# A change to a kernel

A Trainium2 kernel in Tile. Each change is traced through the code before it is run; then its result is given, and at the end why.

## The inputs

From the reference program:

~~~python
D_MODEL = 1024
BATCH = 1
SEQ = 256
DEPTH = 2
CTX_LEN = 256
GRID_W = 64
GLA_HEADS = 4
GLA_KEY = D_MODEL // 2
GLA_VAL = D_MODEL
GLA_DK = GLA_KEY // GLA_HEADS
GLA_DV = GLA_VAL // GLA_HEADS
GLA_GATE_RANK = 16
GLA_TAU = 16.0
GLA_CHUNK = 64
MLA_HEADS = D_MODEL // 128
MLA_Q_RANK = 3 * D_MODEL // 8
MLA_KV_RANK = D_MODEL // 4
MLA_NOPE = 128
MLA_ROPE = 64
MLA_V = 128
MLA_SCALE = (MLA_NOPE + MLA_ROPE) ** -0.5
ROPE_F = MLA_ROPE // 4
ROPE_BASE = 10000.0
Q_BLOCK = 128
CONV_CH = D_MODEL
CONV_WIDTH = 31
D_FF = 128 * ((8 * D_MODEL // 3 + 127) // 128)
FFN_CONV_WIDTH = 3
DN_ALPHA = (2.0 * DEPTH) ** 0.25
DN_BETA = (8.0 * DEPTH) ** -0.25
NORM_EPS = 1e-6
IN_SPLITS = (GLA_KEY, GLA_KEY, GLA_VAL, GLA_VAL, GLA_GATE_RANK, GLA_GATE_RANK,
             MLA_Q_RANK, MLA_KV_RANK, MLA_ROPE, 2 * CONV_CH, 3 * D_MODEL)
N_IN = sum(IN_SPLITS)
N_MIXERS = 4
HEAD_DIM = 64
N_HEADS = D_MODEL // HEAD_DIM
ROT_DIM = HEAD_DIM // 4
ROPE_THETA = 500000.0
N_HEADS_DIL = 8
def setup_inputs(seed=0):
    out = dict(first_inputs(seed))
    for name, value in second_inputs(seed + 1).items():
        if name != "x":
            out[name + "_2"] = value
    return out
def setup_inputs(seed=0):
    import zlib
    import numpy as np
    out = dict(_drawn_inputs(seed))
    spreads = {}
    factors = {'ctx': 7.696,
     'c_ctx': 4.781,
     'b_ada': 5.178,
     'b_in': 8.0,
     'gla_wa_f': 8.0,
     'gla_ba_f': 8.0,
     'gla_wa_b': 8.0,
     'gla_ba_b': 8.0,
     'gla_norm_g': 8.0,
     'mla_q_norm': 8.0,
     'mla_kv_norm': 8.0,
     'mla_wuq': 8.0,
     'mla_wukv': 3.214,
     'mla_wo': 2.933,
     'conv_db': 8.0,
     'conv_ln_g': 8.0,
     'conv_ln_b': 8.0,
     'ffn_db': 8.0,
     'g_ple_2': 7.563}
    for name, (base, spread) in spreads.items():
        noise = np.random.default_rng([zlib.crc32(name.encode()), seed]).standard_normal(out[name].shape)
        drawn = base * np.exp(spread * noise) if base else spread * noise
        out[name] = __import__('jax').numpy.asarray(drawn.astype(out[name].dtype))
    for name, factor in factors.items():
        out[name] = (out[name] * factor).astype(out[name].dtype)
    return out
~~~

## The kernel

This version passes the check below. Parts that the changes do not touch are left out, as marked.

~~~python
from contextlib import ExitStack
from fractions import Fraction
import numpy as np
import concourse.bass as bass
from concourse import mybir
F32 = mybir.dt.float32
F32R = mybir.dt.float32r
BF16 = mybir.dt.bfloat16
I32 = mybir.dt.int32
U8 = mybir.dt.uint8
ALU = mybir.AluOpType
AF = mybir.ActivationFunctionType
AX = mybir.AxisListType
PSUM = bass.MemoryType.PSUM
P = 128
D = 1024
NK = 8
TX = 256
T2 = 512
ALPHA = 4.0 ** 0.25
EPS = 1e-6
MLA_SCALE = 192.0 ** -0.5
FFC = 22
NEG = -1.0e30
CQ, CK, CV, CR = 0, 512, 1024, 2048
CAF, CAB, CMQ, CMKV, CMKR, CCONV, CGATE = 3072, 3088, 3104, 3488, 3744, 3808, 5856
def _fm(v):
    return np.asarray(v).reshape(-1, P).T
def _ws(w, width):
    k, m = w.shape
    return w.reshape(k // P, P, m // width, width).transpose(2, 1, 0, 3).reshape(m // width, P, -1)
def _as(w, kper, width):
    k, n = w.shape
    a = w.reshape(k // (P * kper), kper, P, n // width, width)
    return a.transpose(3, 0, 2, 1, 4).reshape(-1, P, kper * width)
def _pairs(a, b):
    k = a.shape[0]
    return np.stack([a.reshape(k, -1, P), b.reshape(k, -1, P)], axis=2).reshape(k, -1)
def _small(s):
    b = s["b_in"]
    kr = b[CMKR:CMKR + 64]
    af = np.zeros(P, np.float32)
    af[:32] = b[CAF:CAF + 32]
    items = [
        ("b_conv", _fm(b[CCONV:CCONV + 2048])),
        ("b_q", _fm(b[CQ:CQ + 512])),
        ("b_k", _fm(b[CK:CK + 512])),
        ("b_r", _fm(b[CR:CR + 1024])),
        ("b_af", af[:, None]),
        ("b_mla", np.concatenate([_fm(b[CMQ:CMQ + 384]), _fm(b[CMKV:CMKV + 256]), np.concatenate([kr, kr])[:, None]], axis=1)),
        ("b_gate", _fm(b[CGATE:CGATE + 3072])),
        ("dw", s["conv_dw"].reshape(31, 8, P).transpose(2, 1, 0).reshape(P, -1)),
        ("db", _fm(s["conv_db"])),
        ("cg", _fm(s["conv_ln_g"])),
        ("cb", _fm(s["conv_ln_b"])),
        ("glag", _fm(s["gla_norm_g"])),
        ("mqg", _fm(s["mla_q_norm"])),
        ("mkg", _fm(s["mla_kv_norm"])),
        ("l1g", _fm(s["ln1_g"])),
        ("l1b", _fm(s["ln1_b"])),
        ("l2g", _fm(s["ln2_g"])),
        ("l2b", _fm(s["ln2_b"])),
        ("fdw", s["ffn_dw"].reshape(3, 44, P).transpose(2, 1, 0).reshape(P, -1)),
        ("fdb", _fm(s["ffn_db"])),
    ]
    off, n = {}, 0
    for name, a in items:
        off[name] = n
        n += a.shape[1]
    return np.concatenate([a for _, a in items], axis=1), off
_SMALL = {"b_in": (8928,), "conv_dw": (31, 1024), "conv_db": (1024,), "conv_ln_g": (1024,), "conv_ln_b": (1024,),
          "gla_norm_g": (1024,), "mla_q_norm": (384,), "mla_kv_norm": (256,), "ln1_g": (1024,), "ln1_b": (1024,),
          "ln2_g": (1024,), "ln2_b": (1024,), "ffn_dw": (3, 5632), "ffn_db": (5632,)}
_, OFF = _small({k: np.zeros(v, np.float32) for k, v in _SMALL.items()})
G2 = ["g_mix_pre", "g_mix_post", "g_ffn_pre", "g_ffn_post", "g_ple"]
def _consts():
# ... lines 77 to 79 left out
    for h in range(2):
        for ax in range(2):
            for f in range(16):
                i0 = h * 64 + ax * 32 + f
                pa[i0 + 16, i0] = -1.0
                pa[i0, i0 + 16] = 1.0
    pd = np.zeros((P, P), np.float32)
    for h in range(2):
        for f in range(8):
            i0 = h * 64 + f
            pd[i0 + 8, i0] = -1.0
            pd[i0, i0 + 8] = 1.0
    c["k_perm"] = np.concatenate([pa, pd], axis=1)
    t = np.arange(TX)
    inv = (10000.0 ** (-2.0 * np.arange(16, dtype=np.float32) / 32)).astype(np.float32)
    ang = np.zeros((P, TX), np.float32)
    for p in range(P):
        ax, f = (p % 64) // 32, p % 16
        ang[p] = (t // 64 if ax == 0 else t % 64).astype(np.float32) * inv[f]
    c["k_axial"] = np.concatenate([np.cos(ang), np.sin(ang)], axis=1).astype(np.float32)
    j, i = np.arange(P)[:, None], np.arange(P)[None, :]
    m = np.zeros((P, 7, P), np.float32)
    for lv in range(7):
        s = 1 << lv
        m[:, lv] = (j // (2 * s) == i // (2 * s)) & (j // s != i // s)
    c["k_lmask"] = m.reshape(P, -1)
    c["k_tri"] = np.concatenate([np.where(j >= i, -1.0, 0.0), -np.ones((P, P))], axis=1).astype(np.float32)
    c["k_sbm"] = np.concatenate([np.eye(P), np.where(j < i, 0.0, NEG)], axis=1).astype(np.float32)
    dm = np.full((P, 2, 3, TX), NEG)
    for qc in range(2):
        q = qc * P + np.arange(P)[:, None]
        s = np.arange(TX)[None, :]
        for g, dil in enumerate((1, 4, 16)):
            ok = (s <= q) & ((q - s) % dil == 0) & ((q - s) // dil <= 128)
            dm[:, qc, g][ok] = 0.0
    c["k_dmask"] = dm.reshape(P, -1).astype(np.float32)
    fr = (np.float32(500000.0) ** (-np.arange(0, 16, 2, dtype=np.float32) / np.float32(16))).astype(np.float32)
    c["k_freq"] = np.broadcast_to(fr, (P, 8))
    sel = np.zeros((P, 2), np.float32)
    for j in range(0, P, 32):
        sel[j, 0] = sel[j + 1, 1] = 1.0
    c["k_sel"] = sel
    return c
def pack(a):
    o = {}
    f = np.ascontiguousarray
    def put(name, arr):
        o[name] = f(arr)
    put("xT", np.concatenate([a["x"][0].T, a["ctx"][0].T], axis=1).reshape(NK, P, T2))
    put("cT", np.stack([_fm(a["c"][0]), _fm(a["c_ctx"])], axis=2).reshape(P, 16))
    put("ada", np.concatenate([_as(a["w_ada"][l], 4, 256) for l in range(2)]))
    put("bada", np.concatenate([_fm(a["b_ada"][l]) for l in range(2)], axis=1))
    put("small", np.stack([_small({k: a[k][l] for k in _SMALL})[0] for l in range(2)]))
    for l in range(2):
        w = a["w_in"][l]
        put(f"wconv{l}", _ws(_pairs(w[:, CCONV:CCONV + 1024], w[:, CCONV + 1024:CCONV + 2048]), P))
        put(f"wqk{l}", _ws(_pairs(w[:, CQ:CQ + 512], w[:, CK:CK + 512]), P))
        put(f"wv{l}", _as(w[:, CV:CV + 1024], 4, 256))
        put(f"wr{l}", _ws(w[:, CR:CR + 1024], P))
        put(f"waf{l}", _ws(w[:, CAF:CAF + 32], 32))
        kr = w[:, CMKR:CMKR + 64]
        put(f"wmla{l}", _ws(np.concatenate([w[:, CMQ:CMQ + 384], w[:, CMKV:CMKV + 256], kr, kr], axis=1), P))
        put(f"wgate{l}", _ws(w[:, CGATE:CGATE + 3072], P))
        put(f"wo_gla{l}", _ws(a["gla_wo"][l], P))
        put(f"wo_mla{l}", _ws(a["mla_wo"][l], P))
        put(f"wo_conv{l}", _ws(a["conv_wo"][l], P))
        put(f"wout{l}", _ws(a["w_out"][l], P))
        uq = a["mla_wuq"][l].reshape(384, 8, 192)
        put(f"wuqn{l}", _ws(uq[:, :, :128].reshape(384, 1024), P))
        put(f"wuqr{l}", _ws(uq[:, :, 128:].reshape(384, 512), 128))
        ukv = a["mla_wukv"][l].reshape(256, 4, 2, 2, 128).transpose(0, 1, 3, 2, 4)
        put(f"wukv{l}", _ws(ukv.reshape(256, 2048), 512))
        put(f"wup{l}", _ws(_pairs(a["ffn_wup"][l][:, :2816], a["ffn_wup"][l][:, 2816:]), P))
        put(f"wdn{l}", _ws(a["ffn_wdown"][l], P))
        z = np.zeros((33, 2, 512), np.float32)
        z[0:16, 0], z[32, 0] = a["gla_wa_f"][l], a["gla_ba_f"][l]
        z[16:32, 1], z[32, 1] = a["gla_wa_b"][l], a["gla_ba_b"][l]
        put(f"wga{l}", z.reshape(33, 2, 4, P).transpose(2, 0, 1, 3))
        put(f"bv{l}", np.broadcast_to(a["b_in"][l][CV:CV + 1024], (P, 1024)))
    wi = a["w_in_sb_2"][0]
    put("sbqk", _ws(_pairs(wi[:, :1024], wi[:, 1024:2048]), P))
    put("sbv", _as(wi[:, 2048:], 2, 512))
    put("sbo", _ws(a["w_out_sb_2"][0], P))
    wd = a["w_in_dil_2"][0].reshape(1024, 3, 3, 512)
    put("dqk", np.concatenate([_ws(_pairs(wd[:, g, 0], wd[:, g, 1]), P) for g in range(3)]))
    put("dv", np.concatenate([_as(wd[:, g, 2], 2, 512) for g in range(3)]))
    put("dlo", _ws(a["w_out_dil_2"][0], 256))
    for i in range(2):
        put(f"ffi{i}", _ws(a["w_ff_in_2"][i], P))
        put(f"ffo{i}", _ws(a["w_ff_out_2"][i], P))
        put(f"plg{i}", _ws(a["w_ple_gate_2"][i], P))
        put(f"ple{i}", _ws(a["w_ple_2"][i], 512))
    put("pT", np.stack([a["p_2"][i, 0].T.reshape(2, P, TX).transpose(1, 0, 2).reshape(P, 512) for i in range(2)]))
    put("g2", np.concatenate([_fm(a[n + "_2"][i]) for i in range(2) for n in G2], axis=1))
    put("pos", a["positions_2"].astype(np.int32).reshape(2, P).T)
    for k, v in _consts().items():
        put(k, v)
    return o
class Builder:
    HP = 100000
    CAT = ((1, 2), (2, 6))
    AAT = range(8)
    W2 = (4, 4)
    LP = 400
    CPM = 5
    GRP = 3
    GRO = 2
    CONVS = ((0, 1, 1, 1), (1, 1, 1, 1))
    PLB = 3
    ATB = 3
    def __init__(self, tc, I, out, dump=None, upto=None):
        self.tc, self.nc, self.I, self.out = tc, tc.nc, I, out
        self.dumps = dump or {}
        self.upto = upto
        self.n = 0
    def t(self, pool, shape, dt=F32, tag=None, bufs=None):
        self.n += 1
        kw = {}
        if bufs is not None:
            kw["bufs"] = bufs
        return pool.tile(shape, dt, name=f"{tag}_{self.n}", tag=tag, **kw)
    def chunks(self, pool, n, dt, tag, k=NK, bufs=None):
        return [self.t(pool, [P, n], dt, tag, bufs or k) for _ in range(k)]
    marks = None
    def mark(self, name):
        if self.marks is not None:
            self.marks.append((int(self.nc.get_next_instruction_name()[2:]), name))
    def dump(self, name, aps):
        if name in self.dumps:
            for c, ap in enumerate(aps):
                self.nc.gpsimd.dma_start(out=self.dumps[name][:, c, :], in_=ap)
    def tmp(self, n=512, tag="tmp", bufs=2):
        return self.t(self.tp, [P, self.tw], F32, tag, bufs)[:, :n]
    def mmps(self):
        return self.t(self.pmm, [P, 512], F32, "mm")
    def atps(self):
        return self.t(self.pat, [P, 512], F32, "at") if self.pat else self.mmps()
    def bigps(self):
        return self.t(self.pbig, [P, 1024], F32, "big")
    def col(self, n=4):
        return self.t(self.tp, [P, 8], F32, "col", 8)[:, :n]
    def split(self, hi, lo, src):
        self.nc.scalar.copy(out=hi, in_=src)
        self.nc.vector.tensor_tensor(out=lo, in0=src, in1=hi.bitcast(F32), op=ALU.subtract)
    def load(self, ap, width):
        nc = self.nc
        with self.tc.high_priority(self.HP):
            wf = self.t(self.wp, [P, 1024], F32, "wf", self.wb[0])
            nc.sync.dma_start(out=wf[:, :width], in_=ap)
            wh = self.t(self.wp, [P, 1024], F32R, "wh", self.wb[1])
            wl = self.t(self.wp, [P, 1024], F32R, "wl", self.wb[1])
            nc.scalar.copy(out=wh[:, :width], in_=wf[:, :width])
            nc.vector.tensor_tensor(out=wl[:, :width], in0=wf[:, :width], in1=wh[:, :width].bitcast(F32), op=ALU.subtract)
        return wh, wl
    def mm3(self, ps, a, b, first, last):
        mm = self.nc.tensor.matmul
        mm(ps, a[0], b[0], start=first, stop=False)
        mm(ps, a[0], b[1], start=False, stop=False)
        mm(ps, a[1], b[0], start=False, stop=last)
    def ws(self, ap, k, x, c0, c1, width=P, ps=None, k0=0, first=True, last=True):
        w = self.load(ap, k * width)
        m = min(width, P)
        outs = []
        for i in range(max(1, width // P)):
            p = ps if ps is not None else self.mmps()
            for kk in range(k):
                o = kk * width + i * P
                self.mm3(p[:m, : c1 - c0], (w[0][:, o:o + m], w[1][:, o:o + m]),
                         (x[0][k0 + kk][:, c0:c1], x[1][k0 + kk][:, c0:c1]), first and kk == 0, last and kk == k - 1)
            outs.append(p)
        return outs
    def wsg(self, aps, x, c0, c1, k=NK):
        ws = [self.load(ap, k * P) for ap in aps]
        ps = [self.mmps() for _ in aps]
        for kk in range(k):
            for p, w in zip(ps, ws):
                self.mm3(p[:, : c1 - c0], (w[0][:, kk * P:kk * P + P], w[1][:, kk * P:kk * P + P]),
                         (x[0][kk][:, c0:c1], x[1][kk][:, c0:c1]), kk == 0, kk == k - 1)
        return ps
    def wsl(self, aps, x, c0, c1, group):
        group = min(group, self.GRP)
        if group:
            yield from self.wsg(aps[:group], x, c0, c1)
        for ap in aps[group:]:
            yield self.ws(ap, NK, x, c0, c1)[0]
    def as_(self, name, base, nb, x, toks, n=512, kper=2):
        pss = [self.mmps() for _ in toks]
        for b in range(nb):
            w = self.load(self.I[name][base + b], kper * n)
            for ps, tk in zip(pss, toks):
                for kk in range(kper):
                    k = b * kper + kk
                    sl = slice(tk * P, tk * P + P)
                    self.mm3(ps[:, :n], (x[0][k][:, sl], x[1][k][:, sl]),
                             (w[0][:, kk * n:kk * n + n], w[1][:, kk * n:kk * n + n]), k == 0, k == nb * kper - 1)
        return pss
    @staticmethod
    def sub(ap, off, dims):
        return bass.AP(tensor=ap.tensor, offset=ap.offset + off, ap=[ap.ap[0]] + [list(d) for d in dims])
    def pin(self):
        return self.tc.keep_in_program_order(self.nc.scalar.preload_act_table_set("natural_log_exp_and_others"))
    def tokens(self, S, n, ones, ps, o):
        for j in range(n // P):
            self.nc.tensor.matmul(ps[:, o + j:o + j + 1], S[:, j * P:(j + 1) * P], ones, start=True, stop=True)
    def spread(self, cols, n):
        ps = self.atps()
        for j in range(n // P):
            self.nc.tensor.matmul(ps[:, j * P:(j + 1) * P], self.sub(cols, j, [[0, P]]), self.ident, start=True, stop=True)
        return ps
    def rsq(self, v, m):
        r = self.col(m)
        self.nc.gpsimd.tensor_tensor(out=r, in0=v, in1=self.mhalf[:, :m], op=ALU.pow)
        return r
    def rms_cols(self, S, n, ones):
        m = n // P
        ps = self.atps()
        self.tokens(S, n, ones, ps, 0)
        v = self.col(m)
        self.nc.vector.tensor_scalar(out=v, in0=ps[:, :m], scalar1=EPS, scalar2=None, op0=ALU.add)
        return self.rsq(v, m)
    def rms_bc(self, S, n, ones):
        return self.spread(self.rms_cols(S, n, ones), n)
    def sumsq(self, S, c, src, n, sq=None):
        nc = self.nc
        if c == 0:
            nc.scalar.activation(out=S, in_=src, func=AF.Square)
        else:
            sq = self.tmp(n, "sq") if sq is None else sq
            nc.scalar.activation(out=sq, in_=src, func=AF.Square)
            nc.vector.tensor_tensor(out=S, in0=S, in1=sq, op=ALU.add)
    def ln_start(self, pool, n):
        return [self.t(pool, [P, 512], F32, x, 1)[:, :n] for x in ("lnK", "lnS", "lnQ")]
    def ln_chunk(self, st, z, c, n, prev, sq=None):
        nc = self.nc
        K, S, Q = st
        if c == 0:
            ps = self.atps()
            nc.tensor.matmul(ps[:, :n], self.ones128, z, start=True, stop=True)
            nc.scalar.copy(out=K, in_=ps[:, :n])
        nc.vector.tensor_tensor(out=z, in0=z, in1=K, op=ALU.subtract)
        if c == 1:
            nc.vector.tensor_tensor(out=S, in0=prev, in1=z, op=ALU.add)
        elif c > 1:
            nc.vector.tensor_tensor(out=S, in0=S, in1=z, op=ALU.add)
        self.sumsq(Q, c, z, n, sq)
    def ln_end(self, st, n):
        nc = self.nc
        _, S, Q = st
        m = n // P
        ps = self.atps()
        self.tokens(S, n, self.one_1024, ps, 0)
        self.tokens(Q, n, self.one_1024, ps, m)
        mean = self.atps()
        nc.tensor.matmul(mean[:, :n], self.ones1024, S, start=True, stop=True)
        a, b, v = self.col(m), self.col(m), self.col(m)
        nc.vector.tensor_copy(out=a, in_=ps[:, :m])
        nc.vector.scalar_tensor_tensor(out=b, in0=a, scalar=-1.0, in1=a, op0=ALU.mult, op1=ALU.mult)
        nc.vector.scalar_tensor_tensor(out=v, in0=ps[:, m:2 * m], scalar=EPS, in1=b, op0=ALU.add, op1=ALU.add)
        return mean, self.spread(self.rsq(v, m), n)
    def ln_apply(self, z, mean, r, n):
        nc = self.nc
        nc.vector.tensor_tensor(out=z, in0=z, in1=mean[:, :n], op=ALU.subtract)
        nc.vector.tensor_tensor(out=z, in0=z, in1=r[:, :n], op=ALU.mult)
    def ada_next(self):
        next(self.adas, None)
    def ada(self, *a):
        for _ in self.ada_steps(*a):
            pass
    def ada_steps(self, l, cg, pool=None):
        nc = self.nc
        ps = self.mmps()
        for b in range(4):
            with self.tc.high_priority(self.HP):
                wf = self.t(pool, [P, 1024], F32, "wa", 16) if pool else self.t(self.wp, [P, 1024], F32, "wf", self.wb[0])
                nc.sync.dma_start(out=wf, in_=self.I["ada"][l * 48 + cg * 4 + b])
            o = b // 2 * 256
            for kk in range(4):
                nc.tensor.matmul(ps[kk * 32:kk * 32 + 32, o:o + 256], self.cf[:, b % 2 * 4 + kk, :], wf[:, kk * 256:kk * 256 + 256],
                                 start=b % 2 == 0, stop=b % 2 == 1, skip_group_check=True)
            if b < 3:
                yield
        ms = self.tmp(512, "sq")
        nc.scalar.copy(out=ms, in_=ps)
        pt = self.atps()
        for j in range(4):
            nc.tensor.matmul(pt[:, 2 * j:2 * j + 2], ms[:, j * P:(j + 1) * P], self.sel, start=True, stop=True)
        which, half = cg // 2, cg % 2
        dst = self.mod[l][:, which, half * 4:half * 4 + 4, :]
        src = pt[:, 0:8].rearrange("p (a b) -> p a b", b=2)
        add = 1.0 if which in (1, 4) else 0.0
        bias = self.sub(self.bada, l * 48 + cg * 4, [[1, 4], [0, 2]])
        nc.vector.scalar_tensor_tensor(out=dst, in0=src, scalar=add, in1=bias, op0=ALU.add, op1=ALU.add)
        yield
    def modcol(self, l, which, c, s):
        return self.mod[l][:, which, c, s:s + 1]
    def sm(self, l, name, c=0):
        o = OFF[name] + c
        return self.small[l][:, o:o + 1]
    def fold(self, l, which, lg, g, b):
        nc = self.nc
        f = self.t(self.cp, [P, 2, NK, 2], F32, "fold", 2)
        sc, sh = self.mod[l][:, which + 1], self.mod[l][:, which]
        gg = self.sub(self.small[lg], OFF[g], [[1, NK], [0, 2]])
        bb = self.sub(self.small[lg], OFF[b], [[1, NK], [0, 2]])
        nc.vector.tensor_tensor(out=f[:, 0], in0=sc, in1=gg, op=ALU.mult)
        nc.vector.tensor_tensor(out=f[:, 1], in0=sc, in1=bb, op=ALU.mult)
        nc.vector.tensor_tensor(out=f[:, 1], in0=f[:, 1], in1=sh, op=ALU.add)
        return f
    def affine(self, hi, lo, src, scale, bias, streams):
        nc = self.nc
        n = TX * streams
        v = self.tmp(n)
        for s in range(streams):
            sl = slice(s * TX, s * TX + TX)
            nc.scalar.activation(out=v[:, sl], in_=src[:, sl], func=AF.Identity, scale=scale(s), bias=bias(s))
        self.split(hi[:, :n], lo[:, :n], v)
    def conv_proj(self, l, h, cv, st, c, streams):
        nc = self.nc
        n = TX * streams
        pa = self.ws(self.I[f"wconv{l}"][2 * c], NK, h, 0, n)[0]
        yield
        self.mark(f"conv{l}")
        pg = self.ws(self.I[f"wconv{l}"][2 * c + 1], NK, h, 0, n)[0]
        sg = self.tmp(n, "ffu", 3)
        nc.scalar.activation(out=sg, in_=pg[:, :n], func=AF.Sigmoid, bias=self.sm(l, "b_conv", 8 + c), scale=1.0)
        u = self.t(self.cvp, [P, 512], F32, "cvu", 1)[:, :n]
        nc.vector.scalar_tensor_tensor(out=u, in0=pa[:, :n], scalar=self.sm(l, "b_conv", c), in1=sg, op0=ALU.add, op1=ALU.mult)
        yield u
# ... lines 408 to 422 left out
    def conv_post(self, l, cv, st, streams):
        nc = self.nc
        n = TX * streams
        mean, r = self.ln_end(st, n)
        for c in range(NK):
            self.ln_apply(cv[c], mean, r, n)
        for c in range(NK):
            nc.scalar.activation(out=cv[c], in_=cv[c], func=AF.Silu, scale=self.sm(l, "cg", c), bias=self.sm(l, "cb", c))
# ... lines 431 to 450 left out
    def gla_r(self, l, h, r, c, n):
        ps = self.ws(self.I[f"wr{l}"][c], NK, h, 0, n)[0]
        self.nc.scalar.activation(out=r[c], in_=ps[:, :n], func=AF.Silu, bias=self.sm(l, "b_r", c), scale=1.0)
    def gla_af(self, l, h, zt):
        nc = self.nc
        ps = self.ws(self.I[f"waf{l}"][0], NK, h, 0, T2, width=32)[0]
        nc.gpsimd.memset(zt[32:33, :], 1.0)
        nc.scalar.activation(out=zt[0:32, :], in_=ps[:32, :], func=AF.Identity, bias=self.small[l][0:32, OFF["b_af"]:OFF["b_af"] + 1], scale=1.0)
    def gla_qk(self, l, hd, pq, pk, need_ctx):
        nc = self.nc
        qk = self.t(self.gp, [P, 2, T2], F32, "qk", 2)
        nq = T2 if need_ctx else TX
        nc.vector.tensor_scalar(out=qk[:, 0, :nq], in0=pq[:, :nq], scalar1=self.sm(l, "b_q", hd), scalar2=128.0 ** -0.5, op0=ALU.add, op1=ALU.mult)
        nc.scalar.activation(out=qk[:, 1, :], in_=pk, func=AF.Identity, bias=self.sm(l, "b_k", hd), scale=1.0)
        return qk
# ... lines 466 to 484 left out
        nc.scalar.copy(out=pl[:, 2:4, :], in_=self.sub(qk, T2 + s * TX, [[0, 2], [1, TX]]))
# ... lines 486 to 529 left out
    def gla_units(self, l, hd, qk, zt, need_ctx):
        wga = self.t(self.gp, [33, 2, P], F32, "wga", 2)
        self.nc.sync.dma_start(out=wga, in_=self.I[f"wga{l}"][hd])
        pin = self.pin()
        c = self.gla_unit(l, hd, 1, qk, zt, wga, need_ctx, pin)
        x = self.gla_unit(l, hd, 0, qk, zt, wga, True, pin)
        return c, x
    def gla_finish(self, l, hd, units, v, r, need_ctx):
# ... lines 538 to 545 left out
        nc.scalar.copy(out=kt, in_=tp.rearrange("p (a b) -> p a b", a=4))
        sp = self.atps()
# ... lines 548 to 551 left out
        nc.scalar.copy(out=st, in_=sp.rearrange("p (d e) -> p d e", d=2))
        n = T2 if need_ctx else TX
        po = []
        S = self.tmp(n, "S", 1)
# ... lines 556 to 572 left out
    def rope(self, x, perm, cos, sin):
        nc = self.nc
        ps = self.atps()
        nc.tensor.matmul(ps[:, :TX], perm, x, start=True, stop=True)
        u = self.tmp(TX)
        nc.vector.tensor_tensor(out=u, in0=ps[:, :TX], in1=sin, op=ALU.mult)
        nc.vector.tensor_tensor(out=x, in0=x, in1=cos, op=ALU.mult)
        nc.vector.tensor_tensor(out=x, in0=x, in1=u, op=ALU.add)
    def mla_latents(self, l, h, lat, lo, hi, pool=None):
# ... lines 582 to 586 left out
        S = self.t(pool, [P, n], F32, "lS") if pool else self.tmp(n, "S", 1)
# ... lines 588 to 598 left out
    def mla_kr(self, l, h, kr):
        ps = self.ws(self.I[f"wmla{l}"][5], NK, h, 0, T2)[0]
        self.nc.scalar.activation(out=kr, in_=ps, func=AF.Identity, bias=self.sm(l, "b_mla", 5), scale=1.0)
        self.rope(kr[:, 0:TX], self.perm, self.axial[:, 0:TX], self.axial[:, TX:T2])
# ... lines 603 to 628 left out
        ps = self.ws(self.I[f"wuqr{l}"][p], 3, ql, 0, nq)[0]
        nc.scalar.copy(out=qr[:, :nq], in_=ps[:, :nq])
# ... lines 631 to 638 left out
    def mla_probs(self, pr_, kr, u):
        nc = self.nc
        e, s, qc = u
        (qns, qr), (kns, _) = pr_
        es = slice(e * 64, e * 64 + 64)
        k0, nk = (0, T2) if s == 0 else (TX, TX)
        q = slice(s * TX + qc * P, s * TX + qc * P + P)
        sc = self.atps()[:, :nk]
        nc.tensor.matmul(sc, qns[e][:, q], kns[e][:, k0:k0 + nk], start=True, stop=False)
        nc.tensor.matmul(sc, qr[es, q], kr[es, k0:k0 + nk], start=False, stop=True)
        return self.softmax(sc, nk, MLA_SCALE)
# ... lines 650 to 659 left out
        o, pt = st["o"], st["pt"]
# ... lines 661 to 669 left out
    def mla(self, l, lat, kr, y, conv):
# ... lines 671 to 673 left out
        def flush(n):
            while len(wait) > n:
                self.mla_values(*wait.pop(0), st, y, nq)
        for p in range(4):
# ... lines 678 to 681 left out
            for i, u in enumerate(units):
                pr = self.mla_probs(pr_, kr, u)
                flush(1)
                wait.append((pr_, p, u, pr))
                if l == 0 and i in self.AAT:
                    self.ada_next()
                if i in self.CAT[len(units) // 8]:
# ... lines 689 to 692 left out
    def softmax(self, sc, n, scale):
        nc = self.nc
        st = self.col(4)
        nc.vector.tensor_reduce(out=st[:, 0:1], in_=sc, axis=AX.X, op=ALU.max)
        nc.vector.tensor_scalar(out=st[:, 1:2], in0=st[:, 0:1], scalar1=-scale, scalar2=None, op0=ALU.mult)
        pr = self.tmp(n, "ffu", 3)
        nc.scalar.activation(out=pr, in_=sc, func=AF.Exp, bias=st[:, 1:2], scale=scale, accum_out=st[:, 2:3])
        nc.vector.reciprocal(out=st[:, 3:4], in_=st[:, 2:3])
        nc.vector.tensor_scalar(out=pr, in0=pr, scalar1=st[:, 3:4], scalar2=None, op0=ALU.mult)
        return pr
    def merge(self, l, b, name, h, y, mg, n, first, hook):
        nc = self.nc
        for m in range(NK):
            pg = self.ws(self.I[f"wgate{l}"][b * 8 + m], NK, h, 0, n)[0]
            sg = self.tmp(n)
            nc.scalar.activation(out=sg, in_=pg[:, :n], func=AF.Sigmoid, bias=self.sm(l, "b_gate", b * 8 + m), scale=1.0)
            hook(m)
            if l == 0:
                self.ada_next()
            pw = self.ws(self.I[f"{name}{l}"][m], NK, y, 0, n)[0]
            if first:
                nc.vector.tensor_tensor(out=mg[m], in0=pw[:, :n], in1=sg, op=ALU.mult)
            else:
                nc.vector.tensor_tensor(out=sg, in0=pw[:, :n], in1=sg, op=ALU.mult)
                nc.vector.tensor_tensor(out=mg[m], in0=mg[m], in1=sg, op=ALU.add)
    def splitall(self, pool, src, n):
        hi = self.chunks(pool, n, F32R, "yh", bufs=11)
        lo = self.chunks(pool, n, F32R, "yl", bufs=11)
        for c in range(NK):
            self.split(hi[c], lo[c], src[c])
        return hi, lo
    def gated(self, l, ps, c, which, streams):
        u = self.tmp(TX * streams)
        for s in range(streams):
            sl = slice(s * TX, s * TX + TX)
            self.nc.scalar.activation(out=u[:, sl], in_=ps[:, sl], func=AF.Identity, scale=self.modcol(l, which, c, s))
        return u
    def layer(self, l, x_src, h):
# ... lines 731 to 735 left out
        yp = lp.enter_context(tc.tile_pool(name=f"y{l}", bufs=1))
        sm = self.t(yp, [P, self.I["small"].shape[2]], F32, "small")
        nc.sync.dma_start(out=sm, in_=self.I["small"][l])
        self.small[l] = sm
        cv = self.chunks(yp, n, F32, "M")
        r = self.chunks(yp, n, F32, "R")
        cs = ExitStack()
        self.cvp = cs.enter_context(tc.tile_pool(name=f"cv{l}", bufs=1, side="right"))
        cst = self.ln_start(self.tp, n)
        left = list(range(NK))
        def conv_steps():
            for c in left:
                self.mark(f"conv{l}")
                for u in self.conv_proj(l, h, cv, cst, c, ns):
                    if u is None:
                        yield
                with tc.high_priority(-self.LP):
                    self.conv_taps(l, u, cv, cst, c, ns)
                yield
        steps = conv_steps()
        def conv(n=2):
            for _ in range(n):
                next(steps, None)
        lq = ExitStack()
        lk = ExitStack()
        kp = lk.enter_context(tc.tile_pool(name=f"kv{l}", bufs=1, side="right"))
        lat = [[None] * 3 + self.chunks(kp, T2, F32R, f"lat{x}", 2) for x in "hl"]
        kr = self.t(kp, [P, T2], F32, "kr")
        with tc.tile_pool(name=f"gla{l}", bufs=1) as self.gp:
# ... lines 765 to 768 left out
            def qk(hd):
                self.mark(f"glap{l}")
                pq = self.ws(self.I[f"wqk{l}"][2 * hd], NK, h, 0, nq)[0]
                pk = self.ws(self.I[f"wqk{l}"][2 * hd + 1], NK, h, 0, T2)[0]
                return self.gla_qk(l, hd, pq, pk, ctx)
            def units(hd, q):
                self.mark(f"gla{l}")
                return self.gla_units(l, hd, q, zt, ctx)
            def vv(hd):
                self.mark(f"glap{l}")
                return self.gla_v(l, h, hd)
            def fin(hd, u, v):
                self.mark(f"glaf{l}")
                self.gla_finish(l, hd, u, v, r, ctx)
            def rr(*cs_):
                self.mark(f"glap{l}")
                for c in cs_:
                    self.gla_r(l, h, r, c, n)
# ... lines 787 to 802 left out
        ys = lq.enter_context(tc.tile_pool(name=f"ym{l}", bufs=1))
        ym = self.chunks(ys, n, F32, "ym")
        with tc.tile_pool(name=f"lat{l}", bufs=1) as ap:
# ... lines 806 to 809 left out
            with tc.tile_pool(name=f"ls{l}", bufs=1) as sp:
                self.mla_latents(l, h, lat, 0, 3, sp)
            with tc.tile_pool(name=f"mla{l}", bufs=1) as self.ap:
# ... lines 813 to 815 left out
        ysp = lq.enter_context(tc.tile_pool(name=f"ys{l}", bufs=1))
# ... lines 817 to 820 left out
        def convs(m):
            if m % 3 == 1:
                conv()
                self.mark(f"mergeg{l}")
        def post(m):
            if m == self.CPM:
                self.mark(f"convpost{l}")
                self.conv_post(l, cv, cst, ns)
                self.mark(f"mergem{l}")
# ... lines 830 to 844 left out
        for c, ps in enumerate(self.wsl([self.I[f"wout{l}"][c] for c in range(NK)], y, 0, n, 4)):
            u = self.gated(l, ps, c, 2, ns)
            nc.vector.scalar_tensor_tensor(out=z[c], in0=x_src(c), scalar=ALPHA, in1=u, op0=ALU.mult, op1=ALU.add)
            self.ln_chunk(st, z[c], c, n, z[0])
        lq.close()
# ... lines 850 to 858 left out
        for c in range(NK):
            nc.scalar.activation(out=z[c], in_=z[c], func=AF.Identity, scale=self.sm(l, "l1g", c), bias=self.sm(l, "l1b", c))
        self.dump(f"x1_{l}", z)
        zz = self.chunks(yp, n, F32, "M")
        st = self.ln_start(self.tp, n)
        step = 8 if l == 0 else 11
        with tc.tile_pool(name=f"ff{l}", bufs=1) as fp:
            parts = [(a, min(a + step, FFC)) for a in range(0, FFC, step)]
            hid = {}
            def up(i):
                a, b = parts[i]
                k = b - a
                hd = (self.chunks(fp, n, F32R, "fh", k, 2 * step), self.chunks(fp, n, F32R, "fl", k, 2 * step))
                hid[i] = hd
                gen = self.wsl([self.I[f"wup{l}"][j] for j in range(2 * a, 2 * b)], h2, 0, n, 4 if i == 0 else 0)
                for j in range(a, b):
                    uv = []
                    for q in range(2):
                        ps = next(gen)
                        if l == 0:
                            self.ada_next()
                        c = q * 22 + j
                        u = self.tmp(n, "ffu", 3)
                        nc.scalar.activation(out=u, in_=ps[:, :n], func=AF.Identity, scale=self.sm(l, "fdw", c * 3 + 1), bias=self.sm(l, "fdb", c))
                        u2 = u.rearrange("p (s t) -> p s t", t=TX)
                        p2 = ps[:, :n].rearrange("p (s t) -> p s t", t=TX)
                        for k, o, i0 in ((0, slice(1, TX), slice(0, TX - 1)), (2, slice(0, TX - 1), slice(1, TX))):
                            nc.vector.scalar_tensor_tensor(out=u2[:, :, o], in0=p2[:, :, i0], scalar=self.sm(l, "fdw", c * 3 + k),
                                                           in1=u2[:, :, o], op0=ALU.mult, op1=ALU.add)
                        uv.append(u)
                    nc.scalar.activation(out=uv[0], in_=uv[0], func=AF.Silu)
                    nc.vector.tensor_tensor(out=uv[1], in0=uv[0], in1=uv[1], op=ALU.mult)
                    self.split(hd[0][j - a], hd[1][j - a], uv[1])
            def down(i):
                a, b = parts[i]
                for c in range(NK):
                    ps = self.mmps()
                    for k0 in range(a, b, 8):
                        k1 = min(k0 + 8, b)
                        self.ws(self.I[f"wdn{l}"][c][:, k0 * P:k1 * P], k1 - k0, hid[i], 0, n, ps=ps, k0=k0 - a, first=k0 == a, last=k1 == b)
                    if l == 0:
                        self.ada_next()
                    u = self.gated(l, ps, c, 5, ns)
                    if i == 0:
                        nc.vector.scalar_tensor_tensor(out=zz[c], in0=z[c], scalar=ALPHA, in1=u, op0=ALU.mult, op1=ALU.add)
                    else:
                        nc.vector.tensor_tensor(out=zz[c], in0=zz[c], in1=u, op=ALU.add)
                    if i == len(parts) - 1:
                        self.ln_chunk(st, zz[c], c, n, zz[0])
            self.mark(f"ffn{l}")
            up(0)
            for i in range(len(parts)):
                if i + 1 < len(parts):
# ... lines 912 to 916 left out
        xp = xs.enter_context(tc.tile_pool(name=f"x{l}", bufs=1, side="right"))
        out_x = self.chunks(xp, TX, F32, "x")
        h3 = None
        if l == 0:
# ... lines 921 to 925 left out
            for c in range(NK):
                nc.scalar.activation(out=out_x[c], in_=zz[c][:, :TX], func=AF.Identity, scale=self.sm(l, "l2g", c), bias=self.sm(l, "l2b", c))
        else:
            self.hp, self.hw = self.es.enter_context(tc.tile_pool(name="u", bufs=1, side="right")), TX
# ... lines 930 to 937 left out
    def gcol(self, g, c):
        return self.g2[:, g * 8 + c:g * 8 + c + 1]
    def enter(self, hx, g, S, u, c):
        nc = self.nc
        nc.scalar.activation(out=u[0][c], in_=hx[c], func=AF.Copy, scale=self.gcol(g, c))
        nc.vector.scalar_tensor_tensor(out=u[1][c], in0=hx[c], scalar=self.gcol(g, c), in1=u[0][c].bitcast(F32), op0=ALU.mult, op1=ALU.subtract)
        self.sumsq(S, c, hx[c], TX)
    def factor(self, S):
        cols = self.rms_cols(S, TX, self.one_1024)
        ps = self.spread(cols, TX)
        r = self.t(self.tp, [P, TX], F32, "fac", 1)
        self.nc.scalar.copy(out=r, in_=ps[:, :TX])
        return cols, r
    def post(self, hx, g, yt, rs, c):
        nc = self.nc
        u = yt[c]
        nc.vector.scalar_tensor_tensor(out=u, in0=u, scalar=self.gcol(g, c), in1=rs[:, :TX], op0=ALU.mult, op1=ALU.mult)
        nc.vector.tensor_tensor(out=hx[c], in0=hx[c], in1=u, op=ALU.add)
    def take(self, yt, c, ps, S, scale=None):
        nc = self.nc
        if scale is None:
            nc.scalar.copy(out=yt[c], in_=ps[:, :TX])
        else:
            nc.vector.tensor_tensor(out=yt[c], in0=ps[:, :TX], in1=scale, op=ALU.mult)
        self.sumsq(S, c, yt[c], TX)
    def new_h(self):
        k = NK if self.hw == T2 else 2 * NK
        return self.chunks(self.hp, self.hw, F32R, "hh", bufs=k), self.chunks(self.hp, self.hw, F32R, "hl", bufs=k)
    def stat(self):
        return self.t(self.hp, [P, TX], F32, "S2", 2)
# ... lines 968 to 972 left out
        def qk(c):
            nonlocal fac
            q = self.t(self.mp, [P, TX], F32, "sq_", 3)
            k = self.t(self.mp, [P, TX], F32, "sk_", 3)
            pq = next(gen)
            if fac is None:
                fac = self.factor(S)
            nc.vector.scalar_tensor_tensor(out=q, in0=pq[:, :TX], scalar=0.125, in1=fac[1], op0=ALU.mult, op1=ALU.mult)
            nc.vector.tensor_tensor(out=k, in0=next(gen)[:, :TX], in1=fac[1], op=ALU.mult)
            return q, k
# ... lines 983 to 1008 left out
        def values(c, a):
            po = self.atps()
            for kc in range(2):
                for e in range(2):
                    es = slice(e * 64, e * 64 + 64)
                    vs = slice(c * P + e * 64, c * P + e * 64 + 64)
                    if kc == 0:
                        nc.tensor.matmul(po[es, 0:TX], v[:, 0, vs], a[:, e, 0:TX], start=True, stop=False, skip_group_check=True)
                    else:
                        nc.tensor.matmul(po[es, P:TX], v[:, 1, vs], a[:, e, TX:TX + P], start=False, stop=True, skip_group_check=True)
            self.split(o[0][c], o[1][c], po[:, :TX])
# ... lines 1020 to 1031 left out
    def angles(self):
        nc = self.nc
        V = nc.vector
        with self.tc.tile_pool(name="ang", bufs=1) as p:
# ... lines 1036 to 1090 left out
        def proj(qk, j):
            nonlocal fac
            x = qk[:, j // 2, j % 2, :]
            ps = next(gen)
            if fac is None:
                fac = self.factor(S)
            if j % 2 == 0:
                nc.vector.scalar_tensor_tensor(out=x, in0=ps[:, :TX], scalar=0.125, in1=fac[1], op0=ALU.mult, op1=ALU.mult)
            else:
                nc.vector.tensor_tensor(out=x, in0=ps[:, :TX], in1=fac[1], op=ALU.mult)
            self.rope(x, self.dperm, cos, sin)
# ... lines 1102 to 1164 left out
    def block2(self, i, hx, u, S):
        nc, tc = self.nc, self.tc
        gi = i * 5
        I = self.I
        with tc.tile_pool(name=f"b{i}", bufs=1) as bp:
# ... lines 1170 to 1173 left out
            ob = op.enter_context(tc.tile_pool(name=f"o{i}", bufs=1))
# ... lines 1175 to 1181 left out
            with tc.tile_pool(name=f"m{i}", bufs=1) as self.mp:
# ... lines 1183 to 1207 left out
            with tc.tile_pool(name=f"f{i}", bufs=1) as fp:
# ... lines 1209 to 1256 left out
    def build(self):
        nc, tc, I = self.nc, self.tc, self.I
        es = self.es = ExitStack()
        self.xs = ExitStack()
        pool = lambda name, **k: es.enter_context(tc.tile_pool(name=name, bufs=1, **k))
        cp = self.cp = pool("const")
        self.pmm = es.enter_context(tc.tile_pool(name="pmm", bufs=4, space=PSUM))
        pat = ExitStack()
        self.pat = pat.enter_context(tc.tile_pool(name="pat", bufs=4, space=PSUM))
        hs = ExitStack()
        self.wp, self.wb = hs.enter_context(tc.tile_pool(name="w", bufs=1)), (4, 3)
        self.hp, self.hw = hs.enter_context(tc.tile_pool(name="h", bufs=1)), T2
        self.tp, self.tw = hs.enter_context(tc.tile_pool(name="tp", bufs=1)), T2
        def const(name, dt, key):
            a = I[key]
            tl = self.t(cp, list(a.shape), dt, name)
            if dt in (U8, BF16):
                with tc.tile_pool(name=f"{name}_f", bufs=1) as fp:
                    tf = self.t(fp, list(a.shape), F32, name)
                    nc.sync.dma_start(out=tf, in_=a)
                    nc.vector.tensor_copy(out=tl, in_=tf)
            else:
                nc.sync.dma_start(out=tl, in_=a)
            return tl
        def ones(rows, cols, v, name):
            tl = self.t(cp, [rows, cols], F32, name)
            nc.gpsimd.memset(tl, v)
            return tl
        self.mark("ada")
        with tc.high_priority(self.HP):
            ctf = const("ctf", F32, "cT")
            self.sel = const("sel", F32, "k_sel")
            self.bada = const("bada", F32, "bada")
        self.small = {}
        self.one_1024 = ones(P, 1, 1.0 / 1024, "one_1024")
        self.one_384 = ones(P, 1, 1.0 / 384, "one_384")
        self.one_256 = ones(P, 1, 1.0 / 256, "one_256")
        self.ones1024 = ones(P, P, 1.0 / 1024, "ones1024")
        self.ones128 = ones(P, P, 1.0 / 128, "ones128")
        self.mhalf = ones(P, 4, -0.5, "mhalf")
        self.one = ones(P, 1, 1.0, "one")
        self.mod = [self.t(cp, [P, 6, NK, 2], F32, f"mod{l}") for l in range(2)]
        cs = self.t(cp, [P, 16], F32, "csilu")
        nc.scalar.activation(out=cs, in_=ctf, func=AF.Silu)
        self.cf = self.t(cp, [P, NK, 32], F32, "cf")
        nc.gpsimd.memset(self.cf, 0.0)
        nc.vector.tensor_copy(out=self.cf[:, :, 0:2], in_=cs.rearrange("p (k s) -> p k s", s=2))
        todo = [(0, g) for g in (4, 5, 6, 8, 7, 9, 10, 11)] + [(1, g) for g in (0, 2, 1, 3, 4, 5, 6, 8, 7, 9, 10, 11)]
        self.adas = (x for a in todo for x in self.ada_steps(*a))
        h = self.new_h()
        with tc.tile_pool(name="start", bufs=1, side="right") as sp:
            def half(i):
                self.ada(0, 2 + i, sp)
                self.ada(0, i, sp)
                for c in range(i * 4, i * 4 + 4):
                    x = self.t(sp, [P, T2], F32, "x", 8)
                    with tc.high_priority(self.HP):
                        nc.sync.dma_start(out=x, in_=I["xT"][c])
                    self.affine(h[0][c], h[1][c], x, lambda s: self.modcol(0, 1, c, s), lambda s: self.modcol(0, 0, c, s), 2)
            half(0)
            half(1)
        def xt(c):
            x = self.tmp(T2, "ffu", 3)
            nc.sync.dma_start(out=x, in_=I["xT"][c])
            return x
        self.mark("init")
# ... lines 1323 to 1330 left out
        if self.upto == 0:
            for c in range(NK):
                nc.sync.dma_start(out=self.out[:, c, :], in_=hx[c])
            self.xs.close()
            hs.close()
# ... lines 1336 to 1339 left out
        if self.upto == 1:
            for c in range(NK):
                nc.sync.dma_start(out=self.out[:, c, :], in_=hx2[c])
            hs.close()
            pat.close()
# ... lines 1345 to 1347 left out
        self.wp, self.wb = pool("w2"), self.W2
# ... lines 1349 to 1359 left out
        self.pbig = es.enter_context(tc.tile_pool(name="pbig", bufs=2, space=PSUM))
# ... lines 1361 to 1363 left out
def kernel(**inputs):
# ... lines 1365 to 1369 left out
    ins = {n: nc.dram_tensor(n, a.shape, mybir.dt.from_np(a.dtype), kind="ExternalInput").ap() for n, a in arrays.items()}
    out = nc.dram_tensor("out", (P, NK, TX), F32, kind="ExternalOutput").ap()
# ... lines 1372 to 1377 left out
~~~

## The check

Each version is built for the chip and then run in the instruction-level simulator with its race detector on. The run must end, and the outputs must be finite and agree with the reference within bounds. A version can fail by a data race, a semaphore race, a deadlock, NaN or inf, wrong values, a read of memory that it has not written, or a refusal by the build. The simulator fills memory that was never written with NaN and refuses most reads of bytes that still belong to an earlier tile. Tile gives a tile its slot at its first write; tiles of one tag take their slots in the order in which the code first writes them, while other ready work may be reordered; a deadlock over slots is found when the kernel is built.

## Change 1, to the kernel above

~~~diff
--- before.py
+++ after.py
@@ -115,9 +115,9 @@
     c["k_dmask"] = dm.reshape(P, -1).astype(np.float32)
     fr = (np.float32(500000.0) ** (-np.arange(0, 16, 2, dtype=np.float32) / np.float32(16))).astype(np.float32)
     c["k_freq"] = np.broadcast_to(fr, (P, 8))
-    sel = np.zeros((P, 2), np.float32)
-    for j in range(0, P, 32):
-        sel[j, 0] = sel[j + 1, 1] = 1.0
+    sel = np.zeros((P, 8), np.float32)
+    for j in range(4):
+        sel[32 * j, 2 * j] = sel[32 * j + 1, 2 * j + 1] = 1.0
     c["k_sel"] = sel
     return c
 def pack(a):
@@ -127,7 +127,8 @@
         o[name] = f(arr)
     put("xT", np.concatenate([a["x"][0].T, a["ctx"][0].T], axis=1).reshape(NK, P, T2))
     put("cT", np.stack([_fm(a["c"][0]), _fm(a["c_ctx"])], axis=2).reshape(P, 16))
-    put("ada", np.concatenate([_as(a["w_ada"][l], 4, 256) for l in range(2)]))
+    put("ada", np.stack([a["w_ada"][l].reshape(NK, P, 6, D).transpose(2, 0, 1, 3) for l in range(2)]))
+    put("ada0", a["w_ada"][0][:, :2048].reshape(NK, P, 2, 2, 512).transpose(3, 0, 1, 2, 4).reshape(2, NK, P, D))
     put("bada", np.concatenate([_fm(a["b_ada"][l]) for l in range(2)], axis=1))
     put("small", np.stack([_small({k: a[k][l] for k in _SMALL})[0] for l in range(2)]))
     for l in range(2):
@@ -178,7 +179,9 @@
 class Builder:
     HP = 100000
     CAT = ((1, 2), (2, 6))
-    AAT = range(8)
+    AAT = (0, 2, 4, 6)
+    AM = 1
+    AF = (4, 0)
     W2 = (4, 4)
     LP = 400
     CPM = 5
@@ -342,34 +345,43 @@
         nc.vector.tensor_tensor(out=z, in0=z, in1=r[:, :n], op=ALU.mult)
     def ada_next(self):
         next(self.adas, None)
-    def ada(self, *a):
-        for _ in self.ada_steps(*a):
-            pass
-    def ada_steps(self, l, cg, pool=None):
-        nc = self.nc
+    def ada_start(self, half, pool):
         ps = self.mmps()
-        for b in range(4):
+        for k in range(NK):
+            wa = self.t(pool, [P, 1024], F32, "wa", 16)
             with self.tc.high_priority(self.HP):
-                wf = self.t(pool, [P, 1024], F32, "wa", 16) if pool else self.t(self.wp, [P, 1024], F32, "wf", self.wb[0])
-                nc.sync.dma_start(out=wf, in_=self.I["ada"][l * 48 + cg * 4 + b])
-            o = b // 2 * 256
-            for kk in range(4):
-                nc.tensor.matmul(ps[kk * 32:kk * 32 + 32, o:o + 256], self.cf[:, b % 2 * 4 + kk, :], wf[:, kk * 256:kk * 256 + 256],
-                                 start=b % 2 == 0, stop=b % 2 == 1, skip_group_check=True)
-            if b < 3:
+                self.nc.sync.dma_start(out=wa, in_=self.I["ada0"][half, k])
+            self.ada_mm(ps[:, :256], k, [wa[:, j * 256:j * 256 + 256] for j in range(4)])
+        self.ada_end(ps, 2, 0, 0, half * 4)
+    def ada_steps(self, l, which):
+        ps = self.mmps()
+        for k in range(NK):
+            w = []
+            for v in range(2):
+                with self.tc.high_priority(self.HP):
+                    wf = self.t(self.wp, [P, 1024], F32, "wf", self.wb[0])
+                    self.nc.sync.dma_start(out=wf, in_=self.I["ada"][l, which + v, k])
+                w += [wf[:, 0:512], wf[:, 512:1024]]
+            self.ada_mm(ps, k, w)
+            if k < NK - 1:
                 yield
-        ms = self.tmp(512, "sq")
-        nc.scalar.copy(out=ms, in_=ps)
+        self.ada_end(ps, 4, l, which, 0)
+        yield
+    def ada_mm(self, ps, k, w):
+        for j in range(4):
+            self.nc.tensor.matmul(ps[j * 32:j * 32 + 32], self.cf[:, k, :], w[j], start=k == 0, stop=k == NK - 1, skip_group_check=True)
+    def ada_end(self, ps, nm, l, which, c0):
+        nc = self.nc
+        ms = self.tmp(nm * P, "sq")
+        nc.scalar.copy(out=ms, in_=ps[:, :nm * P])
         pt = self.atps()
-        for j in range(4):
-            nc.tensor.matmul(pt[:, 2 * j:2 * j + 2], ms[:, j * P:(j + 1) * P], self.sel, start=True, stop=True)
-        which, half = cg // 2, cg % 2
-        dst = self.mod[l][:, which, half * 4:half * 4 + 4, :]
-        src = pt[:, 0:8].rearrange("p (a b) -> p a b", b=2)
-        add = 1.0 if which in (1, 4) else 0.0
-        bias = self.sub(self.bada, l * 48 + cg * 4, [[1, 4], [0, 2]])
-        nc.vector.scalar_tensor_tensor(out=dst, in0=src, scalar=add, in1=bias, op0=ALU.add, op1=ALU.add)
-        yield
+        for m in range(nm):
+            nc.tensor.matmul(self.sub(pt, 2 * m, [[2 * nm, 4], [1, 2]]), ms[:, m * P:(m + 1) * P], self.sel, start=True, stop=True)
+        for v in range(2):
+            dst = self.mod[l][:, which + v, c0:c0 + 2 * nm, :]
+            src = pt[:, v * 4 * nm:(v + 1) * 4 * nm].rearrange("p (c s) -> p c s", s=2)
+            bias = self.sub(self.bada, l * 48 + (which + v) * 8 + c0, [[1, 2 * nm], [0, 2]])
+            nc.vector.scalar_tensor_tensor(out=dst, in0=src, scalar=1.0 if which + v in (1, 4) else 0.0, in1=bias, op0=ALU.add, op1=ALU.add)
     def modcol(self, l, which, c, s):
         return self.mod[l][:, which, c, s:s + 1]
     def sm(self, l, name, c=0):
@@ -707,7 +719,7 @@
             sg = self.tmp(n)
             nc.scalar.activation(out=sg, in_=pg[:, :n], func=AF.Sigmoid, bias=self.sm(l, "b_gate", b * 8 + m), scale=1.0)
             hook(m)
-            if l == 0:
+            if l == 0 and m < self.AM:
                 self.ada_next()
             pw = self.ws(self.I[f"{name}{l}"][m], NK, y, 0, n)[0]
             if first:
@@ -875,7 +887,7 @@
                     uv = []
                     for q in range(2):
                         ps = next(gen)
-                        if l == 0:
+                        if l == 0 and j % 8 < self.AF[0] and q:
                             self.ada_next()
                         c = q * 22 + j
                         u = self.tmp(n, "ffu", 3)
@@ -896,7 +908,7 @@
                     for k0 in range(a, b, 8):
                         k1 = min(k0 + 8, b)
                         self.ws(self.I[f"wdn{l}"][c][:, k0 * P:k1 * P], k1 - k0, hid[i], 0, n, ps=ps, k0=k0 - a, first=k0 == a, last=k1 == b)
-                    if l == 0:
+                    if l == 0 and c < self.AF[1]:
                         self.ada_next()
                     u = self.gated(l, ps, c, 5, ns)
                     if i == 0:
@@ -1301,13 +1313,12 @@
         self.cf = self.t(cp, [P, NK, 32], F32, "cf")
         nc.gpsimd.memset(self.cf, 0.0)
         nc.vector.tensor_copy(out=self.cf[:, :, 0:2], in_=cs.rearrange("p (k s) -> p k s", s=2))
-        todo = [(0, g) for g in (4, 5, 6, 8, 7, 9, 10, 11)] + [(1, g) for g in (0, 2, 1, 3, 4, 5, 6, 8, 7, 9, 10, 11)]
+        todo = ((0, 2), (0, 4), (1, 0), (1, 2), (1, 4))
         self.adas = (x for a in todo for x in self.ada_steps(*a))
         h = self.new_h()
         with tc.tile_pool(name="start", bufs=1, side="right") as sp:
             def half(i):
-                self.ada(0, 2 + i, sp)
-                self.ada(0, i, sp)
+                self.ada_start(i, sp)
                 for c in range(i * 4, i * 4 + 4):
                     x = self.t(sp, [P, T2], F32, "x", 8)
                     with tc.high_priority(self.HP):
~~~

### Trace

1. The diff, in order.
   - `k_sel` grows from `[P, 2]` to `[P, 8]`, with ones at `[32j, 2j]` and `[32j+1, 2j+1]`.
   - `ada` is packed as `(2, 6, 8, 128, 1024)`, and `ada0` is new, with shape `(2, 8, 128, 1024)`.
   - Constants: `AAT = (0, 2, 4, 6)`, `AM = 1`, `AF = (4, 0)`.
   - `ada`/`ada_steps` become `ada_start`, `ada_steps`, `ada_mm` and `ada_end`. They use tags `wa`, `wf`, `mm`, `at`, `sq` and the tiles `mod[l]`.
   - `merge`, `up` and `down` call `ada_next` less often.
   - `todo` becomes five pairs of `which`, and `half` calls `ada_start`.

2. Does `ada0` deliver the right columns? `w_ada[0][:, :2048]` reshapes to (k, p, v, half, 512) and transposes to (half, k, p, v, 512). A tile row is therefore v=0's 512 columns, then v=1's. `wa[:, j*256:j*256+256]` gives v = j//2 and columns half\*512 + (j%2)\*256 onward. The chunk is half\*4 + (j%2)\*2 + m for m in 0..1. DRAM and tile are both `[128, 1024]`.

3. Does `ada_end` place them? The transposing matmul writes column 2m + 2nm·j + s, because `sel` column 2j+s picks partition 32j+s.
   - With nm=2, v=0 reads columns 0..7, which is j=0,1, and c = (j%2)\*2 + m. `dst` covers `c0:c0+4`, and four pairs match. v=1 reads 8..15.
   - With nm=4, v=0 reads 0..15. For j=1, m=3 the column is 6+8=14, so c=7, and the data is `wf[:, 512:1024]` chunk 3, which is chunk 7.
   - The bias offset `(which+v)*8 + c0` agrees with `_fm` order.

4. Is the PSUM accumulation sound? `ada_mm` writes quadrants 0, 32, 64 and 96 of one bank, with `start=k == 0` and `stop=k == 7`. The Trainium skill (PSUM) states that a first matmul clears bits over the bank in the quadrants it writes only. Each quadrant has its own single start at k=0, so no other quadrant's sums lose their bits. `cf[:, k, :]` has 32 columns and so fills exactly one quadrant. Copying all 128 partitions of `ps` reads written data. The output is 256 or 512 fp32 wide, at most one bank. Contraction is over 128 partitions.
   In `pt` each matmul is a closed group on disjoint columns. A later start clears bits and not data, so earlier columns survive.

5. Does the name `AF` in the class shadow the activation enum? Method bodies resolve `AF.Silu` in module scope, since class scope is not searched. `self.AF[0]` reaches the tuple. No default argument in the class uses `AF`. This closes.

6. Slots for `mm` (4 banks). An `ada_steps` entry now holds one bank over eight steps.
   - `wsg` takes at most `GRP = 3`, so 3+1 = 4.
   - In `up(0)` at q=1, the first of the three banks was already read by the q=0 activation and the two `scalar_tensor_tensor` lines before `ada_next` runs. A new ada bank therefore has a slot.
   - `merge`'s own products use one bank at a time beside it.
   
   The tag's first-write order follows the code, and each release precedes the next need.

7. Slots for `wf` (`wb[0]` = 4). A step takes two, both read by that step's four matmuls right away. `load` takes one and reads it at once. Nothing holds `wf` across steps. In `ada_start`, 8 `wa` tiles per half against 16 buffers fit exactly, at the same size as before.

8. Early modulation values: `half(0)` finishes `mod[0][:, 0:2, 0:4]` and then runs `affine` for c 0..3. `half(1)` does the same for 4..7. The reads in `h` are covered.

9. How many advances does the generator need? Each pair yields at k=0..6 and once after `ada_end`, which is 8. Five pairs need 40. Completion points are (0,2) at 8, (0,4) at 16, (1,0) at 24, (1,2) at 32 and (1,4) at 40.

10. How many advances do the printed lines give?
    - `mla`: `if l == 0 and i in self.AAT` gives 4 per p. Layer 0 has both streams, so 2 heads × 2 streams × 2 query chunks = 8 units, consistent with `CAT[len(units) // 8]` having index 1. Over 4 p that is 16.
    - `merge`: `m < self.AM` gives 1 per branch. `b_gate` has three branches, so 3. Running total 19.
    - `up`: parts are (0,8), (8,16) and (16,22). `j % 8 < 4 and q` hits j=0..3, 8..11 and 16..19, which is 12. Running total 31.
    - `down`: `c < self.AF[1]` with 0 gives none.
    
    The end is 31. Before the change the same sites gave 32 + 24 + 44 + 24 = 124 against a need of 20 × 4 = 80.

11. Layer 0's own reads: `gated(l, ps, c, 2, ns)` at `wout` needs step 8, with 19 done. Values 3, 4 and 5 need step 16 at most, also done. These are written in time. If the hidden input to layer 1 uses `mod[1]` values 0 and 1, that needs step 24, and 31 have run by the end of the feed-forward.

12. Layer 1's reads: `gated(1, ps, c, 2, ns)` uses `mod[1][:, 2]`, which needs step 32. The generator stopped after 31. That is k=6 of pair (1,2), so its last matmul and its `ada_end` never ran. `mod[1][:, 3]` is missing too, and values 4 and 5 never began. Every printed `ada_next` call is guarded by `l == 0`, so layer 1 cannot catch up.

13. Could hidden lines drain `self.adas`? Parts of `layer`, `mla` and `build` are left out, and a drain or more calls could stand there. Extra calls during the GLA phase would leave an ada bank open beside the other `mm` banks of that phase. The old surplus of 44 calls made a drain unnecessary. Nothing printed contains one, so this stays open and the printed count stands at 9 short.

14. What would the shortfall look like? `mod[1]` is one tile in the const pool. It has its slot through the write of values 0 and 1, and its other columns were never written. Those bytes hold NaN. The activation in `gated` scales by them, `u` becomes NaN, and the following `scalar_tensor_tensor` spreads it into `z` on all chunks. No wait depends on the missing write, so nothing hangs.

15. Weighing: layout, selection, PSUM grouping, slots and layer 0 timing close on quoted lines. The one fault is the count: 31 advances against 40 needed, met first at layer 1's `wout` scale. It holds on every schedule unless an unseen line drains the generator. The forecast is a failing run in which NaN appears on the way; the same event could be reported as a read of unwritten memory.

Verdict before the run: it produces NaN or inf (chance of passing: 42 in 100).

### Result

The version read memory that it had not written, or went out of bounds.

~~~text
RuntimeError: Attempt to read data for sbuf tensor mod1_12_94 (id: 17) accessed memory that's uninitialized
~~~

## Trying a fix

Steps 10 to 12 found this. `mod1_12_94` is `mod[1]`; 31 of 40 advances leave its values 2 to 5 unwritten, likely first read by layer 1's `gated`. At least nine more are needed; `down` already has the call site, disabled by the 0 in `AF`.

~~~diff
--- before.py
+++ after.py
@@ -182,5 +182,5 @@
     AAT = (0, 2, 4, 6)
     AM = 1
-    AF = (4, 0)
+    AF = (4, 4)
     W2 = (4, 4)
     LP = 400
~~~

With `c < 4`, the three `down` calls add 12 advances, so 43 meet the need of 40 and the last pair ends in the third `down`. Each ada bank shares the four `mm` slots with one `ps` there, and each step takes two of four `wf` buffers that its matmuls release. Surplus calls return `None`. The remaining risk is a wrong value in layer 1 that the early stop hid, or an unseen line that changes the count. Chance of passing: 90 in 100.

The patched version passed the check.

The pass confirms that the added calls in `down` let the values of `mod[1]` be written before they are read; which instruction met the unwritten bytes stays likely, as the try said, and the patched version was not run on a chip. The patch cures the fault. It gives up the change's choice of no advances in `down`. The guard in `up`, set by the first number of `AF`, is another place to mend. The calls of `merge` and `down` themselves stand in left-out lines, so the count of three of each is inferred from the three branches of `b_gate` and the three parts of the feed-forward.

## Why change 1 failed

The deciding rule is that every value must be written before it is read; it comes from the message and the check. The modulation values of `mod[1]` are written by a generator that moves only when `ada_next` is called, so the number of calls before each reader decides whether its values exist.

Before the change, the same sites made 124 calls against a need of 80, and that surplus protected these reads. By the code, a chip would scale and shift by whatever SBUF held and give wrong results (not run).

The trace in hindsight. The fault was found, but the form put first in the verdict was not what the run reported. Steps 9, 10 and 12 decided it, and their counts hold when recounted.

Step 14 is false in "`u` becomes NaN": the simulator refused the read of `mod1_12_94` as uninitialized, so no NaN was reported in `u` or `z`. Step 15 kept that refusal only as an alternative.

Step 13 rested on left-out lines. The result settles its doubt: no unseen line drained the generator in time. The patched version, with 43 calls counted at the printed sites, fits the same count.

To carry over. When work is handed out by a generator advanced at scattered call sites, and a change alters both its step count and the guards on those sites, total the advances supplied and compare them with those needed before each consumer. A `next(..., None)` hides a surplus, and a shortfall is silent until the unwritten value is read.
